# A change to a kernel

A Trainium2 kernel in Tile for eight cores. Each change is traced through the code before it is run; then its result is given, and at the end why.

## The inputs

From the reference program:

~~~python
D_MODEL = 1024
BATCH = 1
SEQ = 256
DEPTH = 1
HEAD_DIM = 64
BRANCH_HEADS = 6
BRANCH_WIDTH = BRANCH_HEADS * HEAD_DIM
N_BRANCH = 5
MOBA_BLOCK = 256
MOBA_TOPK = 3
MOBA_QCHUNK = 64
DILATED_GROUPS = ((128, 1), (512, 4), (2048, 16))
N_DIL_GROUPS = 3
BAND = 128
FOX_BLOCK = 128
GDN_CHUNK = 64
CONV_K = 4
MEM_LEN = 256
MEM_HEADS = 4
MEM_HEAD_DIM = BRANCH_WIDTH // MEM_HEADS
A_QKV = 3 * BRANCH_WIDTH
B_QK = 2 * N_DIL_GROUPS * BRANCH_WIDTH
B_V = BRANCH_WIDTH
C_QKV = 3 * BRANCH_WIDTH
C_F = BRANCH_HEADS
D_QKV = 3 * BRANCH_WIDTH
D_BETA = BRANCH_HEADS
D_DECAY = BRANCH_HEADS
E_Q = BRANCH_WIDTH
Z_W = N_BRANCH * BRANCH_WIDTH
MERGE_W = N_BRANCH * D_MODEL
IN_SPLIT_SIZES = (A_QKV, B_QK, B_V, C_QKV, C_F, D_QKV, D_BETA, D_DECAY, E_Q, Z_W, MERGE_W)
D_IN = A_QKV + B_QK + B_V + C_QKV + C_F + D_QKV + D_BETA + D_DECAY + E_Q + Z_W + MERGE_W
DEEPNORM_ALPHA = (2 * DEPTH) ** 0.25
DEEPNORM_BETA = (8 * DEPTH) ** -0.25
NEG = -1e30
LN_EPS = 1e-5
RMS_EPS = 1e-6
def setup_float32(seed: int = 0) -> dict:
    key = jax.random.key(0)
    ks = jax.random.split(key, 16)
    nrm = jax.random.normal
    x = nrm(ks[0], (BATCH, SEQ, D_MODEL), jnp.float32)
    mem = nrm(ks[1], (BATCH, MEM_LEN, D_MODEL), jnp.float32)
    mem_ln_g = 1.0 + 0.02 * nrm(ks[2], (D_MODEL,), jnp.float32)
    mem_ln_b = 0.02 * nrm(ks[3], (D_MODEL,), jnp.float32)
    w_in = nrm(ks[4], (DEPTH, D_MODEL, D_IN), jnp.float32) * D_MODEL ** -0.5
    b_in = 0.02 * nrm(ks[5], (DEPTH, D_IN), jnp.float32)
    conv_w = nrm(ks[6], (DEPTH, CONV_K, D_QKV), jnp.float32) * CONV_K ** -0.5
    a_log = jnp.log(jax.random.uniform(ks[7], (DEPTH, BRANCH_HEADS), jnp.float32, 1.0, 16.0))
    dt = jnp.exp(jax.random.uniform(ks[8], (DEPTH, BRANCH_HEADS), jnp.float32, np.log(1e-3), np.log(1e-1)))
    dt_bias = dt + jnp.log(-jnp.expm1(-dt))
    gdn_norm_w = 1.0 + 0.02 * nrm(ks[9], (DEPTH, HEAD_DIM), jnp.float32)
    w_mem_kv = nrm(ks[10], (DEPTH, D_MODEL, 2 * BRANCH_WIDTH), jnp.float32) * D_MODEL ** -0.5
    w_branch = nrm(ks[11], (DEPTH, N_BRANCH, BRANCH_WIDTH, D_MODEL), jnp.float32) * (BRANCH_WIDTH ** -0.5 * DEEPNORM_BETA)
    w_out = nrm(ks[12], (DEPTH, D_MODEL, D_MODEL), jnp.float32) * (D_MODEL ** -0.5 * DEEPNORM_BETA)
    ln_g = 1.0 + 0.02 * nrm(ks[13], (DEPTH, D_MODEL), jnp.float32)
    ln_b = 0.02 * nrm(ks[14], (DEPTH, D_MODEL), jnp.float32)
    return {'x': x, 'mem': mem, 'mem_ln_g': mem_ln_g, 'mem_ln_b': mem_ln_b, 'w_in': w_in, 'b_in': b_in, 'conv_w': conv_w, 'a_log': a_log, 'dt_bias': dt_bias, 'gdn_norm_w': gdn_norm_w, 'w_mem_kv': w_mem_kv, 'w_branch': w_branch, 'w_out': w_out, 'ln_g': ln_g, 'ln_b': ln_b}
def setup_float32(seed=0):
    import zlib
    import numpy as np
    out = dict(_drawn_inputs(seed))
    spreads = {}
    factors = {'mem': 5.7,
     'mem_ln_g': 8.0,
     'mem_ln_b': 24.464,
     'b_in': 8.0,
     'a_log': 2.93,
     'gdn_norm_w': 64.0,
     'w_mem_kv': 5.579,
     'ln_g': 7.523,
     'ln_b': 7.871}
    for name, (base, spread) in spreads.items():
        noise = np.random.default_rng([zlib.crc32(name.encode()), seed]).standard_normal(out[name].shape)
        drawn = base * np.exp(spread * noise) if base else spread * noise
        out[name] = jnp.asarray(drawn.astype(out[name].dtype))
    for name, factor in factors.items():
        out[name] = (out[name] * factor).astype(out[name].dtype)
    return out
def setup_inputs():
    return {k: jnp.asarray(v).astype(jnp.bfloat16) for k, v in setup_float32(0).items()}
~~~

## The kernel

This version passes the check below. Parts that the changes do not touch are left out, as marked.

~~~python
import contextlib
import numpy as np
import ml_dtypes
import concourse.bass as bass
from concourse import mybir
BF = mybir.dt.bfloat16
F16 = mybir.dt.float16
F32 = mybir.dt.float32
AF = mybir.ActivationFunctionType
ALU = mybir.AluOpType
AX = mybir.AxisListType
ET = mybir.EngineType
NEGM = -1e30
ALPHA = 2.0 ** 0.25
GROUPS = [list(range(8))]
ALL = ("core_a", "core_b", "hbm")
OFF_D = 4998
OFF_SM2 = 6150
OFF_EQ = 6162
OFF_Z = 6546
OFF_M = 8466
def input_shard_spec():
    return {"mem": (None, ALL, None), "w_branch": (None, None, None, ALL), "w_out": (None, ALL, None)}
# ... lines 24 to 40 left out
def kernel(tc, ins, outs, dbg=None):
    nc = tc.nc
    out = outs[0]
    V, A, P, T, SP = nc.vector, nc.scalar, nc.gpsimd, nc.tensor, nc.sync
# ... lines 45 to 51 left out
    with contextlib.ExitStack() as es:
# ... lines 53 to 57 left out
        def sb(shape, dt, name):
            return pool.tile(shape, dt, name=name)
        def psP(shape, dt=F32):
            return pP.tile(shape, dt, name="psP", tag="P")
        def psS(shape, dt=F32):
            return pS.tile(shape, dt, name="psS", tag="S")
        def psD(shape, dt=F32):
            return pD.tile(shape, dt, name="psD", tag="D")
        queued = []
        gate = []
        def last_of(engine):
            return next(i.name for i in reversed(list(nc.cur_bb.bb.instructions)) if i.engine == engine)
        def load(out, in_, window=5):
            ins_ = SP.dma_start(out=out, in_=in_).ins
            if gate:
                tc.add_manual_dep(ins_, gate.pop(), mybir.DependencyInfo(mybir.DependencyClass.Sync, mybir.DependencyReason.DATA), reason="load gate")
            if len(queued) >= window:
                tc.add_manual_dep(ins_, queued[-window], mybir.DependencyInfo(mybir.DependencyClass.Sync, mybir.DependencyReason.DATA), reason="load window")
            queued.append(ins_.name)
# ... lines 77 to 80 left out
        A.dma_start(out=x_t[1][:], in_=xv[:, 1])
        memr = sb([128, 256], BF, "memr")
        A.dma_start(out=memr[:], in_=ins["mem"][0].rearrange("s (q f) -> (s q) f", q=4))
        grp = sb([128, 128], F32, "grp")
        brow = sb([1, 36], BF, "brow")
        P.dma_start(out=brow[:, 0:24].rearrange("a (u c) -> a u c", u=2), in_=b_row[:, 4992:4992 + 2 * 1158].rearrange("a (u c) -> a u c", u=2)[:, :, 0:12])
        P.dma_start(out=brow[:, 24:30], in_=ins["a_log"][:, :])
        P.dma_start(out=brow[:, 30:36], in_=ins["dt_bias"][:, :])
        P.dma_start(out=grp[:], in_=tg_d[:, :])
# ... lines 90 to 94 left out
        ident = sb([128, 128], BF, "ident")
        V.memset(ident[:], 1.0)
        P.affine_select(out=ident[:], in_=ident[:], pattern=[[-1, 128]], compare_op=ALU.is_equal, fill=0.0, base=0, channel_multiplier=1)
# ... lines 98 to 106 left out
        U = sb([128, 4, 128], F32, "U")
# ... lines 108 to 111 left out
        P.dma_start(out=cwr[0:4].rearrange("j (f c) -> j f c", f=3),
                    in_=ins["conv_w"][0].rearrange("j (f c) -> j f c", f=3)[:, :, ds(hd * 64, 64)])
        P.dma_start(out=cwr[4:5].rearrange("j (f c) -> j f c", f=3),
                    in_=b_row[:, OFF_D:OFF_D + 1152].rearrange("j (f c) -> j f c", f=3)[:, :, ds(hd * 64, 64)])
        P.dma_start(out=rowm[0:8], in_=ins["mem_ln_g"][:].rearrange("(k p) -> k p", p=128))
        P.dma_start(out=rowm[8:16], in_=ins["mem_ln_b"][:].rearrange("(k p) -> k p", p=128))
        P.affine_select(out=U[:, 0:2], in_=U[:, 0:2], pattern=[[0, 2], [1, 128]], compare_op=ALU.is_ge, fill=0.0, base=0, channel_multiplier=-1)
# ... lines 119 to 131 left out
        def pool_rows():
            P.dma_start(out=rows[0:5], in_=b_row[0, OFF_M:OFF_M + 5120].rearrange("(n c) -> n c", n=5)[:, ds(pid * 128, 128)])
            P.dma_start(out=rows[5:7, 0:96], in_=b_row[0, OFF_EQ:OFF_EQ + 3840].rearrange("(n c) -> n c", n=2)[:, ds(he * 96, 96)])
            P.dma_start(out=bzr[0:1, 0:64], in_=b_row[:, OFF_D:OFF_D + 384][:, ds(hd * 64, 64)])
            P.dma_start(out=bzr[0:1, 64:128], in_=b_row[:, OFF_Z + 1152:OFF_Z + 1536][:, ds(hd * 64, 64)])
            P.dma_start(out=bzr[1:2, 0:64], in_=ins["gdn_norm_w"][:, :])
            P.dma_start(out=bzr[1:2, 64:128], in_=ins["gdn_norm_w"][:, :])
# ... lines 139 to 148 left out
        def load_m(n):
            load(out=wM[n][:], in_=w_in[:, :, OFF_M + 1024 * n:OFF_M + 1024 * n + 1024][:, :, ds(pid * 128, 128)])
# ... lines 151 to 155 left out
        ones = sb([128, 256], BF, "ones")
# ... lines 157 to 167 left out
        Fr = sb([128, 8, 256], BF, "Fr")
# ... lines 169 to 191 left out
        V.tensor_reduce(out=mst[:, 0:1], in_=memr[:], axis=AX.X, op=ALU.add)
        V.scalar_tensor_tensor(out=mjunk[:], in0=memr[:], scalar=1.0, in1=memr[:], op0=ALU.mult, op1=ALU.mult, accum_out=mst[:, 1:2])
# ... lines 194 to 203 left out
        def dummies(n):
            for _ in range(n):
                T.matmul(pwarm[:], lhsT=warm[:, 0:128], rhs=warm[:], start=True, stop=True)
# ... lines 207 to 209 left out
        P.tensor_copy(out=Um[:, 0], in_=U[:, 0])
        P.tensor_scalar(out=Um[:, 1], in0=U[:, 0], scalar1=-1.0, scalar2=None, op0=ALU.add)
        identh = sb([128, 128], F16, "identh")
        V.tensor_copy(out=identh[:], in_=ident[:])
        def mem_stats():
            pms = psD([128, 2])
            T.matmul(pms[:], lhsT=grp[:], rhs=mst[:], start=True, stop=True)
            V.tensor_copy(out=mag[:, 0:2], in_=pms[:])
            V.tensor_tensor(out=mag[:, 2:3], in0=mag[:, 0:1], in1=mag[:, 0:1], op=ALU.mult)
            V.scalar_tensor_tensor(out=mag[:, 3:4], in0=mag[:, 1:2], scalar=1e-5, in1=mag[:, 2:3], op0=ALU.add, op1=ALU.subtract)
            P.tensor_tensor(out=mag[:, 3:4], in0=mag[:, 3:4], in1=mhalf[:, 0:1], op=ALU.pow)
# ... lines 221 to 229 left out
            def kqs(ap):
                return ap.rearrange("p (q t) -> p t q", t=2).unsqueeze(3).to_broadcast([128, 2, 4, 32])
# ... lines 232 to 238 left out
        colz = sb([128, 2], F32, "colz")
        G = sb([128, 2, 2], F32, "G")
        Et = sb([128, 384], F32, "Et")
        def pair():
            return psD([128, 2, 128]), psD([128, 2, 128])
        def split_copy(dst, src):
            A.copy(out=dst[:, 0:2], in_=src[0][:])
            V.tensor_copy(out=dst[:, 2:4], in_=src[1][:])
        def gdn():
# ... lines 248 to 263 left out
            V.tensor_scalar(out=R2[:, :, 0], in0=S4[:, :, 0], scalar1=-1.0, scalar2=0.0, op0=ALU.mult, op1=ALU.max)
            V.tensor_scalar(out=R2[:, :, 1], in0=S4[:, :, 2], scalar1=0.0, scalar2=None, op0=ALU.max)
            ea = sb([128, 2, 2], F32, "ea")
            A.activation(out=ea[:, :, 0], in_=S4[:, :, 3], func=AF.Exp)
            A.activation(out=ea[:, :, 1], in_=S4[:, :, 1], func=AF.Exp, scale=-1.0)
            A.preload_act_table_set("exp_and_others")
            pcw = psD([128, 2, 5])
# ... lines 271 to 275 left out
            for j in range(4):
                V.tensor_scalar(out=dgk[:, j], in0=ident[:], scalar1=cwT[:, 0, j:j + 1], scalar2=None, op0=ALU.mult)
            V.tensor_tensor(out=R2[:], in0=R2[:], in1=W2[:], op=ALU.add)
            V.scalar_tensor_tensor(out=G[:, :, 1], in0=R2[:, :, 1], scalar=-1.0, in1=ea[:, :, 0], op0=ALU.mult, op1=ALU.mult)
            pq = psD([128, 256])
            for k in range(8):
                T.matmul(pq[:], lhsT=wkv[:, k, :], rhs=xT[:, k, :], start=(k == 0), stop=(k == 7))
            dummies(6)
            yield
            V.tensor_scalar(out=hk[:, 3:259], in0=pq[:], scalar1=cwT[:, 0, 4:5], scalar2=None, op0=ALU.add)
            V.tensor_scalar(out=G[:, :, 0], in0=R2[:, :, 0], scalar1=8.0, scalar2=None, op0=ALU.mult)
            pg = psD([128, 3])
            T.matmul(pg[:, 0:2], lhsT=U[:, 0], rhs=G[:, :, 1], start=True, stop=False)
# ... lines 289 to 297 left out
            thD = sb([128, 256], F32, "thD")
            A.activation(out=thD[:], in_=pcv[:], func=AF.Tanh, scale=0.5)
            ngc = sb([128, 3], F32, "ngc")
            V.tensor_scalar(out=ngc[:, 0:2], in0=pg[:, 0:2], scalar1=-1.0, scalar2=None, op0=ALU.mult)
            V.tensor_tensor(out=ngc[:, 2:3], in0=pg[:, 2:3], in1=ngc[:, 0:1], op=ALU.add)
            A.activation(out=Et[:, 0:128], in_=pE[:, 0:128], func=AF.Exp, bias=ngc[:, 0:1])
            A.activation(out=Et[:, 128:256], in_=pE[:, 128:256], func=AF.Exp, bias=ngc[:, 2:3])
            A.activation(out=Et[:, 256:384], in_=pE[:, 256:384], func=AF.Exp, bias=ngc[:, 1:2])
            beta = sb([128, 2], F32, "beta")
            V.tensor_scalar(out=beta[:], in0=ea[:, :, 1], scalar1=1.0, scalar2=None, op0=ALU.add)
            V.reciprocal(out=beta[:], in_=beta[:])
            sil = sb([128, 256], BF, "sil")
            V.scalar_tensor_tensor(out=sil[:], in0=thD[:], scalar=1.0, in1=pcv[:], op0=ALU.add, op1=ALU.mult)
            kT, vT = sil[0:64, :], sil[64:128, :]
            yield
            sq = sb([64, 256], BF, "sq")
            V.tensor_tensor(out=sq[:], in0=kT, in1=kT, op=ALU.mult)
            pK = psD([128, 384])
            T.matmul(pK[:, 0:256], lhsT=kT[:, 0:128], rhs=kT[:, 0:256], start=True, stop=True)
            T.matmul(pK[:, 256:384], lhsT=kT[:, 128:256], rhs=kT[:, 128:256], start=True, stop=True)
            pss = psD([128, 2])
            for t in range(2):
                T.matmul(pss[:, t:t + 1], lhsT=sq[:, 128 * t:128 * t + 128], rhs=ones[0:64, 0:1], start=(t == 0), stop=(t == 1))
            ssk = sb([128, 2], F32, "ssk")
            V.tensor_scalar(out=ssk[:], in0=pss[:], scalar1=4e-6, scalar2=None, op0=ALU.add)
            cj = sb([128, 2], F32, "cj")
            V.reciprocal(out=cj[:], in_=ssk[:])
            V.tensor_tensor(out=cj[:], in0=cj[:], in1=beta[:], op=ALU.mult)
            sv = sb([128, 2], F32, "sv")
            P.tensor_tensor(out=sv[:], in0=ssk[:], in1=phalf[:], op=ALU.pow)
            st_.update(kT=kT, vT=vT, cj=cj, sv=sv)
            dgq = sb([64, 4, 64], BF, "dgq")
            for j in range(4):
                V.tensor_scalar(out=dgq[:, j], in0=ident[0:64, 0:64], scalar1=cwT[0:64, 1, j:j + 1], scalar2=None, op0=ALU.mult)
            st_["dgq"] = dgq
            yield
            NT = sb([128, 384], BF, "NT")
            V.scalar_tensor_tensor(out=NT[:, 0:256], in0=pK[:, 0:256], scalar=cj[:, 0:1], in1=Et[:, 0:256], op0=ALU.mult, op1=ALU.mult)
            V.scalar_tensor_tensor(out=NT[:, 256:384], in0=pK[:, 256:384], scalar=cj[:, 1:2], in1=Et[:, 256:384], op0=ALU.mult, op1=ALU.mult)
            NTd = NT[:].rearrange("p (b c) -> p b c", b=3)[:, 0:3:2, :]
            def bc2(m):
                return m.unsqueeze(1).to_broadcast([128, 2, 128])
            NN = sb([128, 4, 128], BF, "NN")
# ... lines 341 to 351 left out
            def square(N_, name):
                p = pair()
                for h in range(2):
                    for t in range(2):
                        T.matmul(p[h][:, t, :], lhsT=N_[:, 2 - 2 * h + t, :], rhs=N_[:, 2 * h + t, :], start=True, stop=True)
                d = sb([128, 4, 128], BF, name)
                yield
                split_copy(d, p)
                return d
            def prod(Pm, N_, name):
                p = pair()
                T.matmul(p[0][:], lhsT=ident[:], rhs=Pm[:, 0:2], start=True, stop=False)
                for t in range(2):
                    T.matmul(p[0][:, t, :], lhsT=Pm[:, 2 + t, :], rhs=N_[:, t, :], start=False, stop=(t == 1))
                for t in range(2):
                    T.matmul(p[1][:, t, :], lhsT=N_[:, t, :], rhs=Pm[:, 2 + t, :], start=True, stop=True)
                d = sb([128, 4, 128], BF, name)
                yield
                A.copy(out=d[:, 0:2], in_=p[0][:])
                V.tensor_tensor(out=d[:, 2:4], in0=p[1][:], in1=Pm[:, 2:4], op=ALU.add)
                return d
            N2 = yield from square(NN, "N2")
            V.tensor_tensor(out=P1[:], in0=NN[:], in1=ident[:].unsqueeze(1).to_broadcast([128, 4, 128]), op=ALU.add)
            yield
            N4 = yield from square(N2, "N4")
            yield
            P2 = yield from prod(P1, N2, "P2")
            yield
            p8 = psD([128, 2, 128])
# ... lines 381 to 392 left out
            X = yield from prod(P4, N8, "X16")
            yield
            for l in range(3):
                py = [psD([128, 128]), psD([128, 128])]
                Y = sb([128, 2, 128], BF, f"Y{l}")
# ... lines 398 to 404 left out
                if l < 2:
# ... lines 406 to 413 left out
                    V.tensor_tensor(out=Xn[:, 2:4], in0=pz[1][:], in1=X[:, 2:4], op=ALU.add)
                else:
                    pz = [psD([128, 128]), psD([128, 128])]
                    T.matmul(pz[0][:], lhsT=ident[:], rhs=X[:, 2], start=True, stop=False)
# ... lines 418 to 422 left out
                X = Xn
                yield
            bv = st_["bv"]
            Uu = sb([128, 2, 64], BF, "Uu")
            t1 = sb([128, 64], BF, "t1")
# ... lines 428 to 438 left out
            yield
            AT, eq = st_["AT"], st_["eq"]
            po = psD([128, 2, 64])
            T.matmul(po[:, 0, :], lhsT=AT[:, 0:128], rhs=Uu[:, 0], start=True, stop=False)
# ... lines 443 to 448 left out
            for t in range(2):
                A.activation(out=junk[:, t], in_=po[:, t], func=AF.Square, accum_out=so[:, t:t + 1])
            V.tensor_copy(out=Osb[:], in_=po[:])
            V.scalar_tensor_tensor(out=so[:], in0=so[:], scalar=1.0 / 64, in1=eq[:], op0=ALU.mult, op1=ALU.add)
            P.tensor_tensor(out=so[:], in0=so[:], in1=mhalf[:], op=ALU.pow)
            yield
            for t in range(2):
                V.tensor_scalar(out=dgD[:, t], in0=ident[:], scalar1=so[:, t:t + 1], scalar2=None, op0=ALU.mult)
            poT = psD([64, 256])
            for t in range(2):
                T.matmul(poT[:, 128 * t:128 * t + 128], lhsT=Osb[:, t, :], rhs=dgD[:, t, :], start=True, stop=True)
            V.tensor_tensor(out=oDs[:], in0=poT[:], in1=st_["zb"][:], op=ALU.mult)
            cc.remote_dma_broadcast_einops(ogD[:], oDs[:], remote_sem=sD, repeat="R (p j) s -> S (R p) j s", sizes=dict(p=16))
            cc.wait_inc(sD, 16, acquire=[ogD[:]])
            yield
        acc = sb([128, 256], BF, "acc")
        tg = sb([128, 5, 256], F32, "tg")
        st_ = {}
        def fill():
            def proj(ps, w, rhs, yld=True):
                for k in range(8):
                    T.matmul(ps, lhsT=w[:, k, :], rhs=rhs(k), start=(k == 0), stop=(k == 7))
                    if k == 3 and yld:
                        yield
                yield
            pcol = psD([128, 7])
            T.matmul(pcol[:], lhsT=rows[:], rhs=ident[0:7, 0:7], start=True, stop=True)
            V.tensor_copy(out=col[:], in_=pcol[:])
            pcolz = psP([128, 2])
            T.matmul(pcolz[:], lhsT=bzr[:], rhs=ident[0:2, 0:2], start=True, stop=True)
            pq = psP([128, 256])
            yield from proj(pq[:], wqz, lambda k: xT[:, k, :])
            V.tensor_copy(out=colz[:], in_=pcolz[:])
            yield
            V.tensor_scalar(out=hq[:, 3:259], in0=pq[0:64], scalar1=colz[0:64, 0:1], scalar2=None, op0=ALU.add)
            zd = sb([128, 256], F32, "zd")
            V.tensor_scalar(out=zd[64:128], in0=pq[64:128], scalar1=colz[64:128, 0:1], scalar2=None, op0=ALU.add)
            yield
            pcq = psP([64, 256])
            for j in range(4):
                T.matmul(pcq[:], lhsT=st_["dgq"][:, j, :], rhs=hq[:, j:j + 256], start=(j == 0), stop=(j == 3))
            kT, vT, cj, sv = st_["kT"], st_["vT"], st_["cj"], st_["sv"]
            pv = psP([128, 2, 64], BF)
            for t in range(2):
                T.transpose(pv[:, t, :], vT[:, 128 * t:128 * t + 128], ident[64:128, 64:128])
            yield
            tq = sb([64, 256], F32, "tq")
            A.activation(out=tq[:], in_=pcq[:], func=AF.Tanh, scale=0.5)
            yield
            bv = sb([128, 2, 64], BF, "bv")
            for t in range(2):
                A.activation(out=bv[:, t, :], in_=pv[:, t, :], func=AF.Copy, scale=sv[:, t:t + 1])
            st_["bv"] = bv
            qT = sb([64, 256], BF, "qT")
            V.scalar_tensor_tensor(out=qT[:], in0=tq[:], scalar=1.0, in1=pcq[:], op0=ALU.add, op1=ALU.mult)
            pkE = psP([96, 256])
            yield from proj(pkE[:].rearrange("p (r s) -> p r s", r=8), wE[2], lambda k: memg[:, :, k, :])
            sqq = sb([64, 256], BF, "sqq")
            V.tensor_tensor(out=sqq[:], in0=qT[:], in1=qT[:], op=ALU.mult)
            yield
            kE = sb([96, 256], F16, "kE")
            A.copy(out=kE[:], in_=pkE[:])
            kT, vT, cj, sv = st_["kT"], st_["vT"], st_["cj"], st_["sv"]
            pQ = psP([128, 384])
            T.matmul(pQ[:, 0:256], lhsT=kT[:, 0:128], rhs=qT[:], start=True, stop=True)
            T.matmul(pQ[:, 256:384], lhsT=kT[:, 128:256], rhs=qT[:, 128:256], start=True, stop=True)
            psq = psP([128, 2])
            for t in range(2):
                T.matmul(psq[:, t:t + 1], lhsT=sqq[:, 128 * t:128 * t + 128], rhs=ones[0:64, 0:1], start=(t == 0), stop=(t == 1))
            yield
            AT = sb([128, 384], BF, "AT")
            V.scalar_tensor_tensor(out=AT[:, 0:256], in0=pQ[:, 0:256], scalar=cj[:, 0:1], in1=Et[:, 0:256], op0=ALU.mult, op1=ALU.mult)
            V.scalar_tensor_tensor(out=AT[:, 256:384], in0=pQ[:, 256:384], scalar=cj[:, 1:2], in1=Et[:, 256:384], op0=ALU.mult, op1=ALU.mult)
            eq = sb([128, 2], F32, "eq")
            st_.update(AT=AT, eq=eq)
            V.tensor_scalar(out=eq[:], in0=psq[:], scalar1=4e-6, scalar2=2.56e-4, op0=ALU.add, op1=ALU.mult)
            yield
            pqE = psP([96, 128])
            yield from proj(pqE[:], wE[0], lambda k: xT[:, k, ds(qt * 128, 128)], False)
            yield
            qE = sb([96, 128], F16, "qE")
            V.tensor_scalar(out=qE[:], in0=pqE[:], scalar1=col[0:96, 5:6], scalar2=96 ** -0.5, op0=ALU.add, op1=ALU.mult)
            pSE = psP([128, 256])
            T.matmul(pSE[:], lhsT=qE[:], rhs=kE[:], start=True, stop=True)
            zt = sb([128, 256], F32, "zt")
            A.activation(out=zt[64:128], in_=zd[64:128], func=AF.Tanh, scale=0.5)
            yield
            smE = sb([128, 2], F32, "smE")
            V.tensor_reduce(out=smE[:, 0:1], in_=pSE[:], axis=AX.X, op=ALU.max, negate=True)
            pvT = psP([96, 256])
            yield from proj(pvT[:].rearrange("p (r s) -> p r s", r=8), wE[3], lambda k: memg[:, :, k, :])
            PE_ = sb([128, 256], BF, "PE_")
            A.activation(out=PE_[:], in_=pSE[:], func=AF.Exp, bias=smE[:, 0:1], accum_out=smE[:, 1:2])
            yield
            vTE = sb([96, 256], BF, "vTE")
            A.copy(out=vTE[:], in_=pvT[:])
            V.scalar_tensor_tensor(out=zt[64:128], in0=zt[64:128], scalar=1.0, in1=zd[64:128], op0=ALU.add, op1=ALU.mult)
            pzE = psP([96, 128])
            yield from proj(pzE[:], wE[1], lambda k: xT[:, k, ds(qt * 128, 128)], False)
            zb = sb([64, 256], BF, "zb")
            V.tensor_scalar(out=zb[:], in0=zt[64:128], scalar1=colz[64:128, 1:2], scalar2=0.5, op0=ALU.mult, op1=ALU.mult)
            st_["zb"] = zb
            yield
            zE = sb([96, 128], F32, "zE")
            V.tensor_scalar(out=zE[:], in0=pzE[:], scalar1=col[0:96, 6:7], scalar2=None, op0=ALU.add)
            V.reciprocal(out=smE[:, 1:2], in_=smE[:, 1:2])
            pvE = psP([128, 2, 96], BF)
            for t in range(2):
                T.transpose(pvE[:, t, :], vTE[:, 128 * t:128 * t + 128], ident[0:96, 0:96])
            yield
            tE = sb([96, 128], F32, "tE")
            A.activation(out=tE[:], in_=zE[:], func=AF.Tanh, scale=0.5)
            dgE = sb([128, 128], BF, "dgE")
            V.tensor_scalar(out=dgE[:], in0=ident[:], scalar1=smE[:, 1:2], scalar2=0.5, op0=ALU.mult, op1=ALU.mult)
            vE = sb([128, 2, 96], BF, "vE")
            V.tensor_copy(out=vE[:], in_=pvE[:])
            yield
            V.scalar_tensor_tensor(out=zE[:], in0=tE[:], scalar=1.0, in1=zE[:], op0=ALU.add, op1=ALU.mult)
            ptE = psP([128, 2, 128])
            for m in range(2):
                T.matmul(ptE[:, m, :], lhsT=PE_[:, 128 * m:128 * m + 128], rhs=dgE[:], start=True, stop=True)
            yield
            PTE = sb([128, 2, 128], BF, "PTE")
            A.copy(out=PTE[:], in_=ptE[:])
            yield from merge(4)
            poE = psP([96, 128])
            for m in range(2):
                T.matmul(poE[:], lhsT=vE[:, m, :], rhs=PTE[:, m, :], start=(m == 0), stop=(m == 1))
            yield
            V.tensor_tensor(out=oEs[:], in0=poE[:], in1=zE[:], op=ALU.mult)
            cc.remote_dma_broadcast_einops(oER[:], oEs[:], remote_sem=sE, repeat="R p f -> S p R f")
            cc.wait_inc(sE, 16, acquire=[oER[:]])
            for n in (0, 2, 1, 3):
                yield from merge(n)
        def attend():
            Vn = sb([128, 3, 2, 64], BF, "Vn")
            tz = sb([128, 3, 256], F32, "tz")
            gz = sb([128, 3, 256], BF, "gz")
            bq = [Fr[0:64, 1 + g, :] for g in range(3)]
            bk = [Fr[0:64, 4 + g, :] for g in range(3)]
            nmB = sb([128, 3], F32, "nmB")
            smB = sb([128, 3], F32, "smB")
            PB = sb([128, 3, 3, 128], BF, "PB")
            def scores(ps, q, k, forget):
                T.matmul(ps[:, 0:128], lhsT=q[:, 0:128], rhs=k[:, 0:128], start=True, stop=False)
                T.matmul(ps[:, 128:384], lhsT=q[:, 128:256], rhs=k[:, 0:256], start=False, stop=False)
                if forget:
                    T.matmul(ps[:, 0:256], lhsT=G[:, 0, 0:1].to_broadcast([128, 128]), rhs=Um[:].rearrange("p a c -> p (a c)"), start=False, stop=False)
                    T.matmul(ps[:, 256:384], lhsT=G[:, 1, 0:1].to_broadcast([128, 128]), rhs=U[:, 0], start=False, stop=False)
                T.matmul(ps[:, 0:128], lhsT=ident[:], rhs=catd[:, 0:128], start=False, stop=False)
                T.matmul(ps[:, 256:384], lhsT=ident[:], rhs=catd[:, 0:128], start=False, stop=True)
            def norm_diag(n, sums):
                rs = sb([128, 2], F32, f"rs{n}")
                V.reciprocal(out=rs[:], in_=sums)
                dg = sb([128, 2, 128], BF, f"dg{n}")
                for t in range(2):
                    V.tensor_scalar(out=dg[:, t], in0=ident[:], scalar1=rs[:, t:t + 1], scalar2=0.5, op0=ALU.mult, op1=ALU.mult)
                return dg
            def transp(blocks, dg):
                pt = psS([128, 384])
                for b, (t, parts) in enumerate(blocks):
                    for i, ap in enumerate(parts):
                        T.matmul(pt[:, 128 * b:128 * b + 128], lhsT=ap, rhs=dg[:, t], start=(i == 0), stop=(i == len(parts) - 1))
                return pt
            def tcopy(n, pt, copy):
                PT = sb([128, 384], BF, f"PT{n}")
                copy(out=PT[:], in_=pt[:])
                return PT
            def value(n, PT):
                po_ = psS([128, 256])
                T.matmul(po_[64:128, :], lhsT=Vn[:, n, 0, :], rhs=PT[:, 0:256], start=True, stop=False)
                T.matmul(po_[64:128, 128:256], lhsT=Vn[:, n, 1, :], rhs=PT[:, 256:384], start=False, stop=True)
                return po_
            def gated(n, po_):
                V.tensor_tensor(out=oS[64:128, (0, 2, 1)[n], :], in0=po_[64:128, :], in1=gz[64:128, n, :], op=ALU.mult)
            def tri(Pm):
                return [(0, [Pm[:, 0:128]]), (1, [Pm[:, 128:256]]), (1, [Pm[:, 256:384]])]
            def bscore(b, ps):
                qi, ki = ((0, 0), (1, 0), (1, 1))[b]
                for g in range(3):
                    T.matmul(ps[:, g, :], lhsT=bq[g][:, 128 * qi:128 * qi + 128], rhs=bk[g][:, 128 * ki:128 * ki + 128], start=(g == 0), stop=False)
                T.matmul(ps[:], lhsT=ident[:], rhs=(catp if b == 1 else catd).rearrange("p (g c) -> p g c", g=3), start=False, stop=True)
            def bmax(b, ps):
                V.tensor_reduce(out=nmB[:, b:b + 1], in_=ps[:], axis=AX.XY, op=ALU.max, negate=True)
            def bexp(b, ps):
                c = min(b, 1)
                A.activation(out=PB[:, b], in_=ps[:], func=AF.Exp, scale=0.125, bias=nmB[:, c:c + 1], accum_out=smB[:, b:b + 1])
            def maxes(n, ps):
                nm = sb([128, 2], F32, f"nm{n}")
                V.tensor_reduce(out=nm[:, 0:1], in_=ps[:, 0:128], axis=AX.X, op=ALU.max, negate=True)
                V.tensor_reduce(out=nm[:, 1:2], in_=ps[:, 128:384], axis=AX.X, op=ALU.max, negate=True)
                V.tensor_scalar(out=nm[:], in0=nm[:], scalar1=0.125, scalar2=None, op0=ALU.mult)
                return nm
            def exps(n, ps, nm):
                Pm = sb([128, 384], BF, f"Pm{n}")
                sm = sb([128, 2], F32, f"sm{n}")
                A.activation(out=Pm[:, 0:128], in_=ps[:, 0:128], func=AF.Exp, scale=0.125, bias=nm[:, 0:1], accum_out=sm[:, 0:1])
                A.activation(out=Pm[:, 128:384], in_=ps[:, 128:384], func=AF.Exp, scale=0.125, bias=nm[:, 1:2], accum_out=sm[:, 1:2])
                return Pm, sm
            def gate_z(n):
                V.scalar_tensor_tensor(out=gz[64:128, n], in0=tz[64:128, n], scalar=1.0, in1=Fr[64:128, 5 + n, :], op0=ALU.add, op1=ALU.mult)
            psA = psS([128, 384])
            scores(psA, Fr[64:128, 0, :], Fr[64:128, 1, :], False)
            yield
            nmA = maxes(0, psA)
            psC = psS([128, 384])
            scores(psC, Fr[64:128, 2, :], Fr[64:128, 3, :], True)
            yield
            PmA, smA = exps(0, psA, nmA)
            nmC = maxes(2, psC)
            psB = [psS([128, 3, 128])]
            bscore(0, psB[0])
            yield
            PmC, smC = exps(2, psC, nmC)
            bmax(0, psB[0])
            V.tensor_scalar(out=nmB[:, 0:1], in0=nmB[:, 0:1], scalar1=0.125, scalar2=None, op0=ALU.mult)
            dgA = norm_diag(0, smA[:])
            psB.append(psS([128, 3, 128]))
            bscore(1, psB[1])
            yield
            bexp(0, psB[0])
            bmax(1, psB[1])
            dgC = norm_diag(2, smC[:])
            psB.append(psS([128, 3, 128]))
            bscore(2, psB[2])
            yield
            bmax(2, psB[2])
            V.tensor_tensor(out=nmB[:, 1:2], in0=nmB[:, 1:2], in1=nmB[:, 2:3], op=ALU.min)
            V.tensor_scalar(out=nmB[:, 1:2], in0=nmB[:, 1:2], scalar1=0.125, scalar2=None, op0=ALU.mult)
            yield
            bexp(1, psB[1])
            bexp(2, psB[2])
            pvt = psS([128, 2, 2, 64], BF)
            for n, slot in ((0, 0), (1, 7)):
                for t in range(2):
                    T.transpose(pvt[:, n, t, :], Fr[0:64, slot, 128 * t:128 * t + 128], ident[0:64, 0:64])
            yield
            V.tensor_copy(out=Vn[:, 0:2], in_=pvt[:])
            pvt2 = psS([128, 2, 64], BF)
            for t in range(2):
                T.transpose(pvt2[:, t, :], Fr[64:128, 4, 128 * t:128 * t + 128], ident[64:128, 64:128])
            A.activation(out=tz[64:128], in_=Fr[64:128, 5:8, :], func=AF.Tanh, scale=0.5)
            yield
            V.tensor_copy(out=Vn[:, 2], in_=pvt2[:])
            V.tensor_tensor(out=smB[:, 1:2], in0=smB[:, 1:2], in1=smB[:, 2:3], op=ALU.add)
            ptA = transp(tri(PmA), dgA)
            yield
            PTA = tcopy(0, ptA, A.copy)
            gate_z(0)
            ptC = transp(tri(PmC), dgC)
            yield
            PTC = tcopy(2, ptC, V.tensor_copy)
            voA = value(0, PTA)
            yield
            gated(0, voA)
            gate_z(2)
            voC = value(2, PTC)
            yield
            gated(2, voC)
            cc.remote_dma_broadcast_einops(ogA[:], oS[64:128, 0:2], remote_sem=sO, repeat="R (p j) n s -> S (R p) j n s", sizes=dict(p=16))
            cc.wait_inc(sO, 16, acquire=[ogA[:]])
            dgB = norm_diag(1, smB[:, 0:2])
            yield
            ptB = transp([(0, [PB[:, 0, g] for g in range(3)]), (1, [PB[:, 1, g] for g in range(3)]), (1, [PB[:, 2, g] for g in range(3)])], dgB)
            gate_z(1)
            yield
            PTB = tcopy(1, ptB, A.copy)
            yield
            voB = value(1, PTB)
            yield
            gated(1, voB)
            cc.remote_dma_broadcast_einops(ogB[:], oS[64:128, 2], remote_sem=sO2, repeat="R (p j) s -> S (R p) j s", sizes=dict(p=16))
            cc.wait_inc(sO2, 16, acquire=[ogB[:]])
        bMf = sb([128, 5], F32, "bMf")
        def merge(n):
            if n == 4:
                V.tensor_scalar(out=bMf[:], in0=col[:, 0:5], scalar1=0.5, scalar2=None, op0=ALU.mult)
            pg = psP([128, 256])
            for k in range(8):
                T.matmul(pg[:], lhsT=wM[n][:, k, :], rhs=xT[:, k, :], start=(k == 0), stop=(k == 7))
                if k == 3:
                    yield
            yield
            A.activation(out=tg[:, n], in_=pg[:], func=AF.Tanh, scale=0.5, bias=bMf[:, n:n + 1])
        def fields(u, g):
            pf = (psP if (3 * u + g) % 2 == 0 else psS)([128, 256])
            for k in range(8):
                T.matmul(pf[:], lhsT=wf[u][:, k, 128 * g:128 * g + 128], rhs=xT[:, k, :], start=(k == 0), stop=(k == 7))
# ... lines 737 to 739 left out
            for h in range(2):
                dst, src, b = Fs[64 * u:64 * u + 64, 2 * g + h], pf[64 * h:64 * h + 64], colf[64 * h:64 * h + 64, 3 * u + g:3 * u + g + 1]
                if g % 2 == 0:
                    A.activation(out=dst, in_=src, func=AF.Identity, bias=b)
                else:
                    V.tensor_scalar(out=dst, in0=src, scalar1=b, scalar2=None, op0=ALU.add)
            yield
        def first():
            f00 = fields(0, 0)
            next(f00)
            pcf = psD([128, 6])
            T.matmul(pcf[:], lhsT=rowf[:], rhs=ident[0:6, 0:6], start=True, stop=True)
            V.tensor_copy(out=colf[:], in_=pcf[:])
            yield
            yield from f00
            yield from fields(0, 1)
            mem_stats()
            yield from fields(0, 2)
            yield from fields(1, 0)
            mem_norm()
            yield from fields(1, 1)
            yield from fields(1, 2)
            gate.append(last_of(ET.Activation))
            cc.remote_dma_broadcast_einops(Fr[:], Fs[:], remote_sem=sF, rearrange="R p S f -> S p R f")
            cc.wait_inc(sF, 16, acquire=[Fr[:]])
            load(out=wE[0][:], in_=w_in[:, :, OFF_EQ:OFF_EQ + 384][:, :, ds(he * 96, 96)])
            load(out=wE[3][:], in_=wkvm[:, :, 384:768][:, :, ds(he * 96, 96)])
            load(out=wE[1][:], in_=w_in[:, :, OFF_Z + 1536:OFF_Z + 1920][:, :, ds(he * 96, 96)])
            load_m(4)
            load(out=wbrE[:], in_=ins["w_branch"][0, 4].rearrange("(h d) c -> d h c", d=96))
            load_m(0)
            load_m(2)
            load(out=wbr[:].rearrange("p n j c -> p n (j c)"), in_=ins["w_branch"][0, 0:4].rearrange("n (p j) c -> p n (j c)", j=4))
            load_m(1)
            load(out=wout[:], in_=ins["w_out"][0])
            load_m(3)
            for t in range(2):
                load(out=xr[64 * t:64 * t + 64], in_=ins["x"][0, 128 * t:128 * t + 128].rearrange("s (q f) -> (s q) f", q=4)[ds(pid * 64, 64), :])
            for i, nm_ in enumerate(("ln_g", "ln_b")):
                load(out=lng[:, i], in_=ins[nm_][0].rearrange("(q f) -> q f", q=4).unsqueeze(0).to_broadcast([32, 4, 256]))
            yield from fill()
        streams = dict(G=gdn(), F=first(), A=attend())
        order = "GGGFFGFFGFFGFFGFFGFFGFFGFF" + "GFGF" * 4 + "GFAGFAFA" * 20 + "GFAF" * 30
        if dbg is not None:
            log = []
        for n in order:
            if n in streams:
                if dbg is not None:
                    log.append(n)
                if next(streams[n], "end") == "end":
                    del streams[n]
        if dbg is not None:
            print("ORDER", "".join(log))
        assert not streams
        gn = sb([128, 5, 256], F32, "gn")
        ogs = {0: lambda j: ogA[0:96, j, 0, :], 2: lambda j: ogA[0:96, j, 1, :], 1: lambda j: ogB[0:96, j, :], 3: lambda j: ogD[0:96, j, :]}
        gB = sb([128, 256], BF, "gB")
        def branch(n):
            py = psD([128, 256])
            dst = gB[:] if n == 1 else gn[:, n]
            if n == 4:
                for h in range(4):
                    T.matmul(py[:], lhsT=wbrE[:, h, :], rhs=oER[:, 2 * h:2 * h + 2, :].rearrange("p a b -> p (a b)"), start=(h == 0), stop=(h == 3))
            else:
                for j in range(4):
                    T.matmul(py[:], lhsT=wbr[:, n, j, :], rhs=ogs[n](j), start=(j == 0), stop=(j == 3))
            V.scalar_tensor_tensor(out=dst, in0=tg[:, n], scalar=1.0, in1=py[:], op0=ALU.add, op1=ALU.mult)
# ... lines 807 to 809 left out
        P.tensor_tensor(out=acc2[:], in0=gn[:, 4], in1=gn[:, 3], op=ALU.add)
        branch(0)
        P.tensor_tensor(out=gn[:, 0], in0=gn[:, 0], in1=acc2[:], op=ALU.add)
        branch(2)
        V.tensor_tensor(out=acc[:], in0=gn[:, 0], in1=gn[:, 2], op=ALU.add)
        pw = [[psP([128, 512]), psP([128, 512])], [psS([128, 512]), psS([128, 512])]]
        def out_proj(y, first):
            for t in range(2):
                for h in range(2):
                    T.matmul(pw[t][h][:], lhsT=y[:, 128 * t:128 * t + 128], rhs=wout[:, 512 * h:512 * h + 512], start=first, stop=not first)
        out_proj(acc, True)
        branch(1)
        out_proj(gB, False)
        for t, sZ in enumerate((sZ0, sZ1)):
            A.copy(out=Oe[t][:, 0:512], in_=pw[t][0][:])
            V.tensor_copy(out=Oe[t][:, 512:1024], in_=pw[t][1][:])
            cc.remote_dma_broadcast_einops(Zr[64 * t:64 * t + 64], Oe[t][:], remote_sem=sZ, rearrange="R (S p) (q f) -> S (p q) R f", sizes=dict(q=4))
            cc.wait_inc(sZ, 16, acquire=[Zr[64 * t:64 * t + 64]])
        xa = sb([128, 256], F32, "xa")
        V.tensor_scalar(out=xa[:], in0=xr[:], scalar1=ALPHA, scalar2=None, op0=ALU.mult)
        pz = psD([128, 256])
        for r in range(8):
            T.matmul(pz[:], lhsT=ident[:], rhs=Zr[:, r, :], start=(r == 0), stop=(r == 7))
        zf = sb([128, 256], F32, "zf")
        st = sb([128, 2], F32, "st")
        V.scalar_tensor_tensor(out=zf[:], in0=pz[:], scalar=0.5, in1=xa[:], op0=ALU.mult, op1=ALU.add, accum_out=st[:, 0:1])
        zsq = sb([128, 256], F32, "zsq")
        V.scalar_tensor_tensor(out=zsq[:], in0=zf[:], scalar=1.0, in1=zf[:], op0=ALU.mult, op1=ALU.mult, accum_out=st[:, 1:2])
        pst = psD([128, 2])
        T.matmul(pst[:], lhsT=grp[:], rhs=st[:], start=True, stop=True)
        mv = sb([128, 4], F32, "mv")
        V.tensor_copy(out=mv[:, 0:2], in_=pst[:])
        V.tensor_tensor(out=mv[:, 2:3], in0=mv[:, 0:1], in1=mv[:, 0:1], op=ALU.mult)
        V.scalar_tensor_tensor(out=mv[:, 3:4], in0=mv[:, 1:2], scalar=1e-5, in1=mv[:, 2:3], op0=ALU.add, op1=ALU.subtract)
        P.tensor_tensor(out=mv[:, 3:4], in0=mv[:, 3:4], in1=mhalf[:, 0:1], op=ALU.pow)
        V.scalar_tensor_tensor(out=zf[:], in0=zf[:], scalar=mv[:, 0:1], in1=lng[:, 0], op0=ALU.subtract, op1=ALU.mult)
        V.scalar_tensor_tensor(out=fin[:], in0=zf[:], scalar=mv[:, 3:4], in1=lng[:, 1], op0=ALU.mult, op1=ALU.add)
        cc.remote_dma_broadcast_einops(finR[:], fin[:], remote_sem=sFin, repeat="R p f -> S p R f")
        cc.wait_inc(sFin, 16, acquire=[finR[:]])
        for t in range(2):
            (SP if t == 0 else A).dma_start(
                out=out[0, 128 * t:128 * t + 128, :].rearrange("(r p) (q f) -> r (p q) f", r=8, q=4).rearrange("r m f -> m r f"),
                in_=finR[64 * t:64 * t + 64])
        if dbg is not None:
            dbg(nc, locals())
~~~

## The check

Each version is built for the chip and then run in the instruction-level simulator with its race detector on. The run must end, and the outputs must be finite and agree with the reference within bounds. A version can fail by a data race, a semaphore race, a deadlock, NaN or inf, wrong values, a read of memory that it has not written, or a refusal by the build. The simulator fills memory that was never written with NaN and refuses most reads of bytes that still belong to an earlier tile. Tile gives a tile its slot at its first write; tiles of one tag take their slots in the order in which the code first writes them, while other ready work may be reordered; a deadlock over slots is found when the kernel is built. The race detector takes semaphore waits and drains, with what follows from them, as order. Queue order serves between TensorE's matmuls and transposes, except in the row-tile case below; on another engine it does not order a compute instruction's write after an earlier compute instruction's read, whatever the distance. It also counts as data races, when nothing orders them, two engines on one PSUM bank and 32-partition quadrant, reads included; two matmuls from different row tiles of one tiling mode into one bank and quadrant; and two Pool instructions in which different Q7 cores both read or both write the same 16 partitions, the cores being counted from each operand's start partition. A wait on an engine's compute instruction covers its earlier compute instructions. Most reads of SBUF or PSUM bytes last written under another tensor's name are refused, padding included.

## Change 1, to the kernel above

~~~diff
--- before.py
+++ after.py
@@ -482,7 +482,7 @@
             yield
             V.tensor_scalar(out=hq[:, 3:259], in0=pq[0:64], scalar1=colz[0:64, 0:1], scalar2=None, op0=ALU.add)
             zd = sb([128, 256], F32, "zd")
-            V.tensor_scalar(out=zd[64:128], in0=pq[64:128], scalar1=colz[64:128, 0:1], scalar2=None, op0=ALU.add)
+            A.activation(out=zd[64:128], in_=pq[64:128], func=AF.Identity, bias=colz[64:128, 0:1])
             yield
             pcq = psP([64, 256])
             for j in range(4):
@@ -494,6 +494,10 @@
             yield
             tq = sb([64, 256], F32, "tq")
             A.activation(out=tq[:], in_=pcq[:], func=AF.Tanh, scale=0.5)
+            zt = sb([128, 256], F32, "zt")
+            A.activation(out=zt[64:128], in_=zd[64:128], func=AF.Tanh, scale=0.5)
+            P.tensor_scalar(out=zt[64:128], in0=zt[64:128], scalar1=1.0, scalar2=None, op0=ALU.add)
+            P.tensor_tensor(out=zt[64:128], in0=zt[64:128], in1=zd[64:128], op=ALU.mult)
             yield
             bv = sb([128, 2, 64], BF, "bv")
             for t in range(2):
@@ -506,6 +510,9 @@
             sqq = sb([64, 256], BF, "sqq")
             V.tensor_tensor(out=sqq[:], in0=qT[:], in1=qT[:], op=ALU.mult)
             yield
+            zb = sb([64, 256], BF, "zb")
+            V.tensor_scalar(out=zb[:], in0=zt[64:128], scalar1=colz[64:128, 1:2], scalar2=0.5, op0=ALU.mult, op1=ALU.mult)
+            st_["zb"] = zb
             kE = sb([96, 256], F16, "kE")
             A.copy(out=kE[:], in_=pkE[:])
             kT, vT, cj, sv = st_["kT"], st_["vT"], st_["cj"], st_["sv"]
@@ -530,8 +537,6 @@
             V.tensor_scalar(out=qE[:], in0=pqE[:], scalar1=col[0:96, 5:6], scalar2=96 ** -0.5, op0=ALU.add, op1=ALU.mult)
             pSE = psP([128, 256])
             T.matmul(pSE[:], lhsT=qE[:], rhs=kE[:], start=True, stop=True)
-            zt = sb([128, 256], F32, "zt")
-            A.activation(out=zt[64:128], in_=zd[64:128], func=AF.Tanh, scale=0.5)
             yield
             smE = sb([128, 2], F32, "smE")
             V.tensor_reduce(out=smE[:, 0:1], in_=pSE[:], axis=AX.X, op=ALU.max, negate=True)
@@ -542,12 +547,8 @@
             yield
             vTE = sb([96, 256], BF, "vTE")
             A.copy(out=vTE[:], in_=pvT[:])
-            V.scalar_tensor_tensor(out=zt[64:128], in0=zt[64:128], scalar=1.0, in1=zd[64:128], op0=ALU.add, op1=ALU.mult)
             pzE = psP([96, 128])
             yield from proj(pzE[:], wE[1], lambda k: xT[:, k, ds(qt * 128, 128)], False)
-            zb = sb([64, 256], BF, "zb")
-            V.tensor_scalar(out=zb[:], in0=zt[64:128], scalar1=colz[64:128, 1:2], scalar2=0.5, op0=ALU.mult, op1=ALU.mult)
-            st_["zb"] = zb
             yield
             zE = sb([96, 128], F32, "zE")
             V.tensor_scalar(out=zE[:], in0=pzE[:], scalar1=col[0:96, 6:7], scalar2=None, op0=ALU.add)
@@ -570,7 +571,7 @@
             yield
             PTE = sb([128, 2, 128], BF, "PTE")
             A.copy(out=PTE[:], in_=ptE[:])
-            yield from merge(4)
+            yield
             poE = psP([96, 128])
             for m in range(2):
                 T.matmul(poE[:], lhsT=vE[:, m, :], rhs=PTE[:, m, :], start=(m == 0), stop=(m == 1))
@@ -578,7 +579,8 @@
             V.tensor_tensor(out=oEs[:], in0=poE[:], in1=zE[:], op=ALU.mult)
             cc.remote_dma_broadcast_einops(oER[:], oEs[:], remote_sem=sE, repeat="R p f -> S p R f")
             cc.wait_inc(sE, 16, acquire=[oER[:]])
-            for n in (0, 2, 1, 3):
+        def merges():
+            for n in (4, 0, 2, 1, 3):
                 yield from merge(n)
         def attend():
             Vn = sb([128, 3, 2, 64], BF, "Vn")
@@ -597,12 +599,15 @@
                     T.matmul(ps[:, 256:384], lhsT=G[:, 1, 0:1].to_broadcast([128, 128]), rhs=U[:, 0], start=False, stop=False)
                 T.matmul(ps[:, 0:128], lhsT=ident[:], rhs=catd[:, 0:128], start=False, stop=False)
                 T.matmul(ps[:, 256:384], lhsT=ident[:], rhs=catd[:, 0:128], start=False, stop=True)
-            def norm_diag(n, sums):
+            def norm_diag(n, sums, engine=None):
                 rs = sb([128, 2], F32, f"rs{n}")
                 V.reciprocal(out=rs[:], in_=sums)
                 dg = sb([128, 2, 128], BF, f"dg{n}")
                 for t in range(2):
-                    V.tensor_scalar(out=dg[:, t], in0=ident[:], scalar1=rs[:, t:t + 1], scalar2=0.5, op0=ALU.mult, op1=ALU.mult)
+                    if engine is None:
+                        V.tensor_scalar(out=dg[:, t], in0=ident[:], scalar1=rs[:, t:t + 1], scalar2=0.5, op0=ALU.mult, op1=ALU.mult)
+                    else:
+                        engine.tensor_scalar(out=dg[:, t], in0=ident[:], scalar1=rs[:, t:t + 1], scalar2=0.5, op0=ALU.mult, op1=ALU.mult)
                 return dg
             def transp(blocks, dg):
                 pt = psS([128, 384])
@@ -646,11 +651,15 @@
                 A.activation(out=Pm[:, 128:384], in_=ps[:, 128:384], func=AF.Exp, scale=0.125, bias=nm[:, 1:2], accum_out=sm[:, 1:2])
                 return Pm, sm
             def gate_z(n):
-                V.scalar_tensor_tensor(out=gz[64:128, n], in0=tz[64:128, n], scalar=1.0, in1=Fr[64:128, 5 + n, :], op0=ALU.add, op1=ALU.mult)
+                P.tensor_scalar(out=tz[64:128, n], in0=tz[64:128, n], scalar1=1.0, scalar2=None, op0=ALU.add)
+                P.tensor_tensor(out=gz[64:128, n], in0=tz[64:128, n], in1=Fr[64:128, 5 + n, :], op=ALU.mult)
             psA = psS([128, 384])
             scores(psA, Fr[64:128, 0, :], Fr[64:128, 1, :], False)
             yield
             nmA = maxes(0, psA)
+            A.activation(out=tz[64:128], in_=Fr[64:128, 5:8, :], func=AF.Tanh, scale=0.5)
+            for n in (0, 2, 1):
+                gate_z(n)
             psC = psS([128, 384])
             scores(psC, Fr[64:128, 2, :], Fr[64:128, 3, :], True)
             yield
@@ -668,7 +677,7 @@
             yield
             bexp(0, psB[0])
             bmax(1, psB[1])
-            dgC = norm_diag(2, smC[:])
+            dgC = norm_diag(2, smC[:], P)
             psB.append(psS([128, 3, 128]))
             bscore(2, psB[2])
             yield
@@ -687,21 +696,18 @@
             pvt2 = psS([128, 2, 64], BF)
             for t in range(2):
                 T.transpose(pvt2[:, t, :], Fr[64:128, 4, 128 * t:128 * t + 128], ident[64:128, 64:128])
-            A.activation(out=tz[64:128], in_=Fr[64:128, 5:8, :], func=AF.Tanh, scale=0.5)
             yield
             V.tensor_copy(out=Vn[:, 2], in_=pvt2[:])
             V.tensor_tensor(out=smB[:, 1:2], in0=smB[:, 1:2], in1=smB[:, 2:3], op=ALU.add)
             ptA = transp(tri(PmA), dgA)
             yield
             PTA = tcopy(0, ptA, A.copy)
-            gate_z(0)
             ptC = transp(tri(PmC), dgC)
             yield
             PTC = tcopy(2, ptC, V.tensor_copy)
             voA = value(0, PTA)
             yield
             gated(0, voA)
-            gate_z(2)
             voC = value(2, PTC)
             yield
             gated(2, voC)
@@ -710,7 +716,6 @@
             dgB = norm_diag(1, smB[:, 0:2])
             yield
             ptB = transp([(0, [PB[:, 0, g] for g in range(3)]), (1, [PB[:, 1, g] for g in range(3)]), (1, [PB[:, 2, g] for g in range(3)])], dgB)
-            gate_z(1)
             yield
             PTB = tcopy(1, ptB, A.copy)
             yield
@@ -778,8 +783,8 @@
             for i, nm_ in enumerate(("ln_g", "ln_b")):
                 load(out=lng[:, i], in_=ins[nm_][0].rearrange("(q f) -> q f", q=4).unsqueeze(0).to_broadcast([32, 4, 256]))
             yield from fill()
-        streams = dict(G=gdn(), F=first(), A=attend())
-        order = "GGGFFGFFGFFGFFGFFGFFGFFGFF" + "GFGF" * 4 + "GFAGFAFA" * 20 + "GFAF" * 30
+        streams = dict(G=gdn(), F=first(), A=attend(), M=merges())
+        order = "GGGFFGFFGFFGFFGFFGFFGFFGFF" + "GFGF" * 4 + "GAGF" * 4 + "GAGMF" * 3 + "GAGMFA" * 10 + "GAMF" * 30
         if dbg is not None:
             log = []
         for n in order:
~~~

### Trace

1. Hunks in order.
- zd: the add of colz[64:128,0] moves from V to an A Identity with bias; it reads PSUM pq[64:128].
- zt: Tanh, then Pool add 1 and Pool multiply by zd, directly after tq.
- zb: moves up, ahead of kE.
- The old zt and zb lines go.
- `merge(4)` in fill becomes a bare `yield`; the merges move to stream M (tag P, wM, tg, bMf).
- norm_diag takes an engine; dgC uses Pool.
- gate_z becomes two Pool instructions; the tz Tanh and the three gate_z calls move into attend's second trip.
- `streams` and `order` change.

2. Build-time order. The prefix is unchanged: 8 pairs of F plus 8 gives F=24; 3+7+8 gives G=18. Is `st_` filled before use? The rest of the order is "GAGF"*4, "GAGMF"*3, "GAGMFA"*10, "GAMF"*30. If a `fields` call yields three times (lines 737-739 are left out), `first` spends 18 trips before fill, so pcq with `st_["dgq"]` falls in F23, inside the unchanged prefix. F24 is tq and zt, F25 sets bv, F28 sets zb, F29 sets AT. In the new order F25 follows G20, F28 follows G26, F29 follows G28.

3. When does gdn ask? In the old order F29 came with G22 and the old zb (F37) with G27, so the passing code reads zb in G28 or later. New zb after G26 is therefore early enough. bv was set after G19 and now after G20. AT is read before zb and now needs a G trip of 29 or more. Visible yields alone before bv: pq, sil, dgq, N2 with its follower, N4 with its follower, P2 with its follower, X16 with its follower, three in the loop: 14. The hidden parts contain N8, P4 and, in each loop trip, the y and z matmuls and their evacuations. Whether these bring the AT trip past 28 depends on lines left out; this remains a small risk.

4. Do all streams end? F has 24+4+3+10+30=71 trips against about 43. M has 43 against 11 (five merges, two yields each, plus the last activation). A has 4+3+20+30=57 against roughly 20. G has 18+8+6+20+30=82 against some 40. `assert not streams` holds on these counts.

5. Fr before attend. First A is after G19 and F24; `cc.wait_inc(sF, 16, acquire=[Fr[:]])` is in F19 by the count above, so the tz Tanh reads Fr[64:128,5:8] after the gather in code. `scores(psC, ..., True)` reads G and Um, written in the prefix. No missing writer.

6. Tag P with two interleaved users. Can a merge's pg wait for a slot whose reader needs a later P tile? At the first M trip fill has just written pQ and psq (F28). Their readers, AT and eq, use cj, Et and the tiles themselves. pg then takes a slot, and pqE follows. pg's reader is `A.activation(out=tg[:, n], ...)`, which needs only pg and bMf, and bMf needs col from F19. Middle trip: pSE is read by smE and by PE_, neither needing pvT or pg; pvT by vTE; ptE by PTE; poE by oEs with zE, whose pzE is earlier. Each P reader depends on its own tile and earlier ones, so no cycle arises from the printed lines. wM loads hang on SP windows and one Activation gate before fill, not on P slots.

7. Tag S. `bexp(1, psB[1])` needs nmB from psB[2], so two S tiles are live at once. M and fill use only P and gdn only D, and fields end by F18, before A. The S sequence inside attend is as before.

8. PSUM bank of pq: V reads pq[0:64], A reads pq[64:128]. The Trainium skill's PSUM page puts collisions at bank and 32-partition quadrant; partitions 0-63 and 64-127 are separate quadrants. Both follow the last matmul of proj and both precede the slot's release. Closed by the slices themselves.

9. Operand legality. `P.tensor_scalar(out=zt[64:128], ...)` and `P.tensor_tensor` touch only SBUF: zt, zd, tz, gz and Fr. dgC reads ident, rs2 and writes dg2, all SBUF; the skill's rule that GpSimd cannot reach PSUM is kept. The bias colz[64:128,0:1] is an fp32 [64,1] operand on pq's partitions.

10. Who writes what is read? zt[64:128]: A, then Pool in place, then V into zb. zd[64:128]: A Identity in F22 before the Tanh in F24. tz[64:128]: A writes all three slots, then Pool adds one to slot n, then multiplies. gz slot n is complete before `gated(n, ...)` on V. zb is written in F28 and read by oDs. All under their own names.

11. Pool cores. An operand starting at partition 64 gives core 0 partitions 64-79, whereas a 128-partition operand gives them to core 4. Do two Pool instructions meet on the same bytes with different splits? zt, zd, tz, gz and Fr are used by Pool in the printed lines only as [64:128]; ident, rs2, dg2, ssk, so and gn only from partition 0. The add and the multiply on zt keep one split, as do those on tz. The in-place rewrite of zt after an earlier read and write is a dependency that Tile tracks. The detector counts partitions whatever the bytes, so gate_z against dgC needs an order between them, although the bytes differ and no shared memory is touched.

12. Values. (tz+1)*Fr and (zt+1)*zd are the former single instruction in two, with the intermediate kept in F32. Identity with bias equals the V add. merge(4) still sets bMf first, as M starts with n=4. tg is read in `branch`, after all streams end.

13. Collectives. sO, sO2, sD and sE remain separate with one broadcast and one `wait_inc` of 16 each; each send still precedes its own wait, and all cores run the same order. The added Pool work depends on no remote arrival except Fr.

14. Weighing. No certain fault was found. The riskiest new accesses are the Pool instructions from partition 64 beside those from 0. Second is AT's trip against gdn, resting on left-out yields. The forecast is a pass.

Verdict before the run: it passes the check (chance of passing: 73 in 100).

### Result

The version deadlocked.

~~~text
concourse.bass_interp.DeadlockException: Deadlock detected!
Tile psP_880 (needed by I-881, InstMatmult from kernel.py::470) is waiting for a slot of tag 'P' of pool 'pp' (bufs=2); all of that tag's slots are held by psP_858, psP_873.
If the tiles on a line above must be live at the same time, raise bufs= for their tag or give some of them another tag.
Core 0, ins I-882, InstMatmult from kernel.py::470 deadlocked waiting for instruction I-881, InstMatmult from kernel.py::470 to start in instruction I-882
Core 0, ins I-883, InstMatmult from kernel.py::470 deadlocked waiting for instruction I-882, InstMatmult from kernel.py::470 to start in instruction I-883
Core 0, ins I-888, InstMatmult from kernel.py::624 deadlocked waiting for instruction I-884, InstMatmult from kernel.py::470 to start in instruction I-888
Core 0, ins I-889, InstMatmult from kernel.py::625 deadlocked waiting for instruction I-888, InstMatmult from kernel.py::624 to start in instruction I-889
Core 0, ins I-890, InstTensorTensor from kernel.py::628 deadlocked waiting for instruction I-888, InstMatmult from kernel.py::624 to complete in instruction I-890
Core 0, ins I-890, InstTensorTensor from kernel.py::628 deadlocked waiting for instruction I-889, InstMatmult from kernel.py::625 to complete in instruction I-890
Core 0, ins I-892, InstMatmult from kernel.py::624 deadlocked waiting for instruction I-889, InstMatmult from kernel.py::625 to start in instruction I-892
Core 0, ins I-892, InstMatmult from kernel.py::624 deadlocked waiting for instruction I-888, InstMatmult from kernel.py::624 to start in instruction I-892
Core 0, ins I-893, InstMatmult from kernel.py::625 deadlocked waiting for instruction I-888, InstMatmult from concourse/ke
~~~

## Trying a fix

The message is cut in its last line. `psP_880` is `pvT`: I-881 to I-884 are its first four matmuls (line 470), made by `fill` just before attend's `value(0, PTA)` (I-888, I-889, lines 624 and 625). Counting back, `psP_873` is the `pg` of `merge(2)`, allocated in M's fifth trip with only k=0..3 issued, and `psP_858` is `pSE`. Both slots of tag P are taken. The other four matmuls of `pg` are written after those of `pvT`, and line 624 waiting for I-884 shows that TensorE order holds them back. `PE_`, the last reader of `pSE`, is written later still, likely behind that `pg`'s Tanh on the scalar engine. Stream M set this off. A merge must finish its tile within one trip, and `pSE` must be read before `pvT`; otherwise a later `pg` meets `pSE` and `pvT`. The first `pg` likewise meets live `pQ` and `psq`, so M moves behind F there.

~~~diff
--- before.py
+++ after.py
@@ -541,8 +541,8 @@
             smE = sb([128, 2], F32, "smE")
             V.tensor_reduce(out=smE[:, 0:1], in_=pSE[:], axis=AX.X, op=ALU.max, negate=True)
+            PE_ = sb([128, 256], BF, "PE_")
+            A.activation(out=PE_[:], in_=pSE[:], func=AF.Exp, bias=smE[:, 0:1], accum_out=smE[:, 1:2])
             pvT = psP([96, 256])
             yield from proj(pvT[:].rearrange("p (r s) -> p r s", r=8), wE[3], lambda k: memg[:, :, k, :])
-            PE_ = sb([128, 256], BF, "PE_")
-            A.activation(out=PE_[:], in_=pSE[:], func=AF.Exp, bias=smE[:, 0:1], accum_out=smE[:, 1:2])
             yield
             vTE = sb([96, 256], BF, "vTE")
@@ -732,8 +732,7 @@
             for k in range(8):
                 T.matmul(pg[:], lhsT=wM[n][:, k, :], rhs=xT[:, k, :], start=(k == 0), stop=(k == 7))
-                if k == 3:
-                    yield
-            yield
             A.activation(out=tg[:, n], in_=pg[:], func=AF.Tanh, scale=0.5, bias=bMf[:, n:n + 1])
+            yield
+            yield
         def fields(u, g):
             pf = (psP if (3 * u + g) % 2 == 0 else psS)([128, 256])
@@ -785,5 +784,5 @@
             yield from fill()
         streams = dict(G=gdn(), F=first(), A=attend(), M=merges())
-        order = "GGGFFGFFGFFGFFGFFGFFGFFGFF" + "GFGF" * 4 + "GAGF" * 4 + "GAGMF" * 3 + "GAGMFA" * 10 + "GAMF" * 30
+        order = "GGGFFGFFGFFGFFGFFGFFGFFGFF" + "GFGF" * 4 + "GAGF" * 4 + "GAGFM" * 3 + "GAGMFA" * 10 + "GAMF" * 30
         if dbg is not None:
             log = []
~~~

Each `pg` is now filled and read before another P tile is named. By the trip count it then meets at most one live tile of `fill`: none, `pqE`, `pSE`, `pvT` or `pzE`, so two slots suffice. M still ends, after ten yields, and no tile or byte is added. The risks left are a merge that waits for a `wM` load held by a placement in left-out lines, and a race in the change's new Pool work that the deadlock hid. Chance of passing: 71 in 100.

The patched version passed the check.

The run confirms that the deadlock is gone; it tests no hunk alone and was not on a chip. The patch cures the fault but orders more than needed. "A merge must finish its tile within one trip" is false: with `PE_` ahead of `pvT`, `pSE` frees a slot while a `pg` is half filled. The order change was not needed either: `AT` and `eq` wait for nothing behind `pg`. Given up is the interleaving of a merge's halves with `fill`.

## Why change 1 failed

The rule comes from the message and the code: with two slots, a third tile can be written only if a holder's last reader waits for nothing queued behind that write, on any engine. Before the change `yield from merge(4)` and the loop over the other merges ran inside `fill`, so program order kept every `pg` apart from `pSE` and `pvT`. That `PE_` is held behind the Tanh of that `pg` is read from the order of the code; the cut message does not show it. The fault lies in slots and order at build time, not in data.

On a chip. The build stops while the instructions are being ordered, so no program exists and nothing reaches a chip.

The trace in hindsight. Step 6 went wrong: "Each P reader depends on its own tile and earlier ones, so no cycle arises from the printed lines." It tested data dependence only and left out queue order and the `yield` at `k == 3` inside both `proj` and `merge`. It checked `pg` against `pQ` and `psq` at the first M trip, where both readers are free to run, and then passed over the middle trips with a list of readers instead of a count of live tiles.

The trip numbers of step 2, which hold, sufficed. They rest on three yields in each `fields` call, which left-out lines decide; the message agrees, since four matmuls of line 470 stand just before attend's line 624. F32 writes `pSE`, and "GAGMFA" puts M5 directly before F33. M3 and M5 each finish one merge and open the next, so F33 asks for a third tile. The patched version has `PE_` read `pSE` before that.

Step 14 ranked the Pool start partitions as the riskiest and never listed tag `P`; the patched version keeps those Pool instructions and passes. Step 7 also errs in saying that `fill` uses only P, since `pcol = psD([128, 7])` takes tag `D`; this has no part in the deadlock.

To carry over. When a stream that allocates from a shared tag is split out and interleaved with another, count the tiles of that tag live at every allocation, including those half accumulated across a `yield`. Then check that, wherever the slots are full, some holder's last reader waits for nothing queued behind the new tile's first write.
